# A change to a kernel

A Trainium2 kernel in Tile. Each change is traced through the code before it is run; then its result is given, and at the end why.

## The inputs

From the reference program:

~~~python
D_MODEL = 1024
BATCH = 1
SEQ = 2048
DEPTH = 1
DEC_BATCH = 8
DEC_SEQ = 4
PAST_LEN = 512
PAGE_SIZE = 128
MIX_WIDTH = D_MODEL
DIFF_WIDTH = MIX_WIDTH // 2
RET_WIDTH = MIX_WIDTH - DIFF_WIDTH
DIFF_V_DIM = 128
N_DIFF_HEADS = DIFF_WIDTH // DIFF_V_DIM
DIFF_QK_DIM = DIFF_V_DIM // 2
ROT_DIM = DIFF_QK_DIM // 4
ROPE_THETA = 500000.0
RET_V_DIM = 128
N_RET_HEADS = RET_WIDTH // RET_V_DIM
RET_QK_DIM = RET_V_DIM // 2
RET_THETA = 10000.0
RET_CHUNK = 128
Q_BLOCK = 128
D_FF = -(-8 * D_MODEL // (3 * 256)) * 256
NORM_EPS = 1e-6
SUBLN_EPS = 1e-5
SPLIT_SIZES = (
    N_DIFF_HEADS * 2 * DIFF_QK_DIM,
    N_DIFF_HEADS * 2 * DIFF_QK_DIM,
    N_DIFF_HEADS * DIFF_V_DIM,
    N_RET_HEADS * RET_QK_DIM,
    N_RET_HEADS * RET_QK_DIM,
    N_RET_HEADS * RET_V_DIM,
    RET_WIDTH,
)
IN_WIDTH = sum(SPLIT_SIZES)
SPLIT_POINTS = tuple(int(s) for s in np.cumsum(SPLIT_SIZES)[:-1])
kernel_name = 'hymba_diffattn_retnet_step'
_drawn_inputs = setup_inputs
def setup_inputs(seed: int = 0) -> dict:
    key = jax.random.key(seed)
    ks = jax.random.split(key, 16)
    n_pages = PAST_LEN // PAGE_SIZE
    n_used = DEC_BATCH * n_pages
    n_phys = n_used + max(1, n_used // 4)
    def normal(k, shape, scale):
        return jax.random.normal(k, shape, jnp.float32) * scale
    page_table = jax.random.permutation(ks[0], n_phys)[:n_used].reshape(DEC_BATCH, n_pages).astype(jnp.int32)
    return {
        'x_prompt': normal(ks[1], (BATCH, SEQ, D_MODEL), 1.0),
        'x_sample': normal(ks[2], (DEC_BATCH, DEC_SEQ, D_MODEL), 1.0),
        'cache_diff_k': normal(ks[3], (DEPTH, n_phys, PAGE_SIZE, N_DIFF_HEADS, 2, DIFF_QK_DIM), 1.0),
        'cache_diff_v': normal(ks[4], (DEPTH, n_phys, PAGE_SIZE, N_DIFF_HEADS, DIFF_V_DIM), 1.0),
        'state_ret': normal(ks[5], (DEPTH, DEC_BATCH, N_RET_HEADS, RET_QK_DIM, RET_V_DIM), 0.5),
        'page_table': page_table,
        'norm_mix_g': 1.0 + normal(ks[6], (DEPTH, D_MODEL), 0.02),
        'w_in': normal(ks[7], (DEPTH, D_MODEL, IN_WIDTH), D_MODEL ** -0.5),
        'diff_lambda': normal(ks[8], (DEPTH, 4, DIFF_QK_DIM), 0.1),
        'diff_subln_g': 1.0 + normal(ks[9], (DEPTH, DIFF_V_DIM), 0.02),
        'w_out': normal(ks[10], (DEPTH, MIX_WIDTH, D_MODEL), MIX_WIDTH ** -0.5),
        'norm_ffn_g': 1.0 + normal(ks[11], (DEPTH, D_MODEL), 0.02),
        'w_ffn_in': normal(ks[12], (DEPTH, D_MODEL, 2 * D_FF), D_MODEL ** -0.5),
        'w_ffn_out': normal(ks[13], (DEPTH, D_FF, D_MODEL), D_FF ** -0.5),
        'norm_final_g': 1.0 + normal(ks[14], (D_MODEL,), 0.02),
    }
def setup_inputs(seed=0):
    import zlib
    import numpy as np
    out = dict(_drawn_inputs(seed))
    spreads = {}
    factors = {'diff_subln_g': 4.954, 'norm_ffn_g': 4.475, 'norm_final_g': 2.864}
    for name, (base, spread) in spreads.items():
        noise = np.random.default_rng([zlib.crc32(name.encode()), seed]).standard_normal(out[name].shape)
        drawn = base * np.exp(spread * noise) if base else spread * noise
        out[name] = __import__('jax').numpy.asarray(drawn.astype(out[name].dtype))
    for name, factor in factors.items():
        out[name] = (out[name] * factor).astype(out[name].dtype)
    return out
~~~

## The kernel

This version passes the check below. Parts that the changes do not touch are left out, as marked.

~~~python
import math
from contextlib import ExitStack
from itertools import chain
import numpy as np
import concourse.bacc as bacc
import concourse.bass as bass
import concourse.tile as tile
from concourse import mybir
from concourse.bass_utils import run_bass_kernel_spmd
F32 = mybir.dt.float32
F32R = mybir.dt.float32r
BF16 = mybir.dt.bfloat16
I32 = mybir.dt.int32
AF = mybir.ActivationFunctionType
ALU = mybir.AluOpType
AX = mybir.AxisListType
PSUM = bass.MemoryType.PSUM
DRAM = bass.MemoryType.DRAM
P = 128
S = 2048
DB = 8
DT = 4
NS = DB * DT
T = S + NS
D = 1024
KT = D // P
NQ = S // P
NH = 4
DFF = 2816
NF = DFF // P
PAST = 512
NPG = PAST // P
EPS = 1e-6
SUB_EPS = 1e-5
LAM_INIT = 0.8 - 0.6 * math.exp(-0.3 * 0)
QK_SCALE = 0.125
def bc(ap, axis, shape):
    return ap.unsqueeze(axis).broadcast_to(shape)
class Step:
    def __init__(self, nc, tc, a):
        self.nc, self.tc, self.a = nc, tc, a
    def run(self):
        tc = self.tc
        with (
            tc.tile_pool(name="dram", bufs=1, space=DRAM) as dram,
            tc.tile_pool(name="const", bufs=1) as const,
        ):
            self.qk_d = dram.tile([2, NH, 2, 2, 64, S], F32R, name="qk_d")
            self.cat_d = dram.tile([T, D], F32, name="cat_d")
            self.v_d = dram.tile([S, NH * P], F32, name="v_d")
            self.x2_d = dram.tile([T, D], F32, name="x2_d")
            self.x2t_d = dram.tile([2, P, KT, T], F32R, name="x2t_d")
            self.constants(const)
            self.qs_t = const.tile([P, NH, NS], F32, name="qs_t")
            self.ks_t = const.tile([P, NH, NS], F32, name="ks_t")
            self.vs = const.tile([NS, NH * P], F32, name="vs")
            keep = tc.tile_pool(name="keep", bufs=1)
            kp = keep.__enter__()
            self.rot_s = kp.tile([NS, 8, 64], F32, name="rot_s")
            self.gate_s = kp.tile([NS, 512], F32, name="gate_s")
            self.rv_s = kp.tile([NS, 512], F32, name="rv_s")
# ... lines 62 to 64 left out
    def constants(self, pool):
        nc, a = self.nc, self.a
        def load(name, shape, dt=F32):
            t = pool.tile(shape, dt, name=name)
            nc.gpsimd.dma_start(t, a[name])
            return t
# ... lines 71 to 73 left out
        self.half = pool.tile([P, 8], F32, name="half")
        nc.vector.memset(self.half, -0.5)
        lamb = pool.tile([P, 4, 64], F32, name="lamb")
        nc.gpsimd.dma_start(lamb, a["lamb"].partition_broadcast(P))
        pr = pool.tile([P, 2, 64], F32, name="lampr")
        for j in range(2):
            nc.vector.tensor_tensor(pr[:, j], lamb[:, 2 * j], lamb[:, 2 * j + 1], ALU.mult)
        sm = pool.tile([P, 2], F32, name="lamsm")
        nc.vector.tensor_reduce(sm, pr, AX.X, ALU.add)
        ex = pool.tile([P, 2], F32, name="lamex")
        nc.scalar.activation(ex, sm, AF.Exp)
        self.neglam = pool.tile([P, 1], F32, name="neglam")
        nc.vector.tensor_tensor(self.neglam, ex[:, 1:2], ex[:, 0:1], ALU.subtract)
        nc.vector.tensor_scalar(self.neglam, self.neglam, LAM_INIT, None, ALU.subtract)
        self.gsub = pool.tile([P, P], F32, name="gsub")
        nc.gpsimd.dma_start(self.gsub, a["gsub"].partition_broadcast(P))
        nc.vector.tensor_scalar(self.gsub, self.gsub, 1.0 - LAM_INIT, None, ALU.mult)
    def rsqrt_mean(self, out, ss, n, eps, eng=None):
        nc = self.nc
        w = out.shape[-1]
        (eng or nc.vector).tensor_scalar(out, ss, 1.0 / n, eps, ALU.mult, ALU.add)
        nc.gpsimd.tensor_tensor(out, out, self.half[: out.shape[0], :w], ALU.pow)
    def split(self, hi, lo, src):
        nc = self.nc
        nc.scalar.copy(hi, src)
        nc.vector.tensor_tensor(lo, src, hi.bitcast(F32), ALU.subtract)
    def rope(self, out, x, t, m, off, width, units):
        nc, rp = self.nc, self.rope_t
        hw = width // 2
        tmp = self.rows.tile([P, units, width], F32, tag="rtmp", name="rtmp", bufs=1)
# ... lines 104 to 115 left out
    def projection(self):
        nc, tc, a = self.nc, self.tc, self.a
        order = (1, 2, 0, 3, 5, 4)
        with (
            tc.tile_pool(reuse_waits="tile", name="pa", bufs=1) as pa,
            tc.tile_pool(reuse_waits="tile", name="px", bufs=1) as px,
            tc.tile_pool(reuse_waits="tile", name="pw", bufs=1) as pw,
            tc.tile_pool(reuse_waits="tile", name="rows", bufs=2) as rows,
            tc.tile_pool(reuse_waits="tile", name="ps", bufs=1, space=PSUM) as ps,
        ):
            self.rows, self.ps = rows, ps
            gmix = pa.tile([P, KT], F32, name="gmix")
            nc.gpsimd.dma_start(gmix, a["gmix"])
            self.rope_t = pa.tile([P, NQ + 1, 160], F32, name="rope_t")
            nc.gpsimd.dma_start(self.rope_t, a["rope"])
            self.rmask = pa.tile([P, NH, P], F32, name="rmask")
            nc.gpsimd.dma_start(self.rmask, a["rmask"])
            self.rdec = pa.tile([P, 10], F32, name="rdec")
            nc.gpsimd.dma_start(self.rdec, a["rdec"])
            self.state = None
            for g in range(4):
# ... lines 137 to 139 left out
                def load_w(b, kp):
                    wr = pw.tile([P, 2, 512], F32, tag="wr", name="wr", bufs=2)
                    nc.sync.dma_start(wr, a["w_in"][b, :, 2 * kp : 2 * kp + 2, :])
                    wh = pw.tile([P, 2, 512], F32R, tag="wh", name="wh", bufs=6)
                    wl = pw.tile([P, 2, 512], F32R, tag="wl", name="wl", bufs=6)
                    self.split(wh, wl, wr)
                    wts[b, kp] = (wh, wl)
                for kp in range(KT // 2):
                    xr = px.tile([P, 2, 512], F32, tag="xr", name="xr", bufs=2)
                    nc.sync.dma_start(xr, a["xt"][:, 2 * kp : 2 * kp + 2, 512 * g : 512 * g + 512])
                    h = px.tile([P, 2, 512], F32R, tag="xh", name="xh", bufs=5)
                    l = px.tile([P, 2, 512], F32R, tag="xl", name="xl", bufs=5)
# ... lines 152 to 160 left out
                if g == 0:
                    xsr = px.tile([P, KT, NS], F32, name="xsr")
                    nc.sync.dma_start(xsr, a["xt"][:, :, S:])
                    xs = px.tile([P, KT, 2, NS], F32R, name="xs")
                    nc.vector.tensor_tensor(xsr, xsr, bc(gmix, 2, [P, KT, NS]), ALU.mult)
                    self.split(xs[:, :, 0], xs[:, :, 1], xsr)
                ss = rows.tile([P, 8], F32, tag="ss", name="ss", bufs=2)
                if g == 0:
                    nc.vector.memset(ss, 1.0)
                for i, t in enumerate(tiles):
                    m = NS if t == NQ else P
                    xrow = rows.tile([P, D], F32, tag="xrow", name="xrow", bufs=1)
                    nc.sync.dma_start(xrow[:m], a["xr"][P * t : P * t + m, :])
                    nc.scalar.activation(xrow[:m], xrow[:m], AF.Square, accum_out=ss[:m, i : i + 1])
                rstd = rows.tile([P, 8], F32, tag="rstd", name="rstd", bufs=2)
                rstd8 = rows.tile([P, 8], F32, tag="rstd8", name="rstd8", bufs=2)
# ... lines 177 to 180 left out
                for bi, b in enumerate(order):
# ... lines 182 to 184 left out
                    for i, t in enumerate(tiles):
                        m = NS if t == NQ else P
                        z = ps.tile([P, 512], F32, tag="z", name="z", bufs=3)
# ... lines 188 to 208 left out
                        elif b == 3:
                            raw = rows.tile([P, 2, 4, 64], F32, tag="rraw", name="rraw", bufs=1)
# ... lines 211 to 213 left out
                            rot = self.rot_s if t == NQ else rows.tile([P, 8, 64], F32, tag="rot", name="rot", bufs=4)
                            self.rope(rot[:m], raw[:m].rearrange("p a h d -> p (a h) d"), t, m, 32, 64, 8)
                            rqk[t] = rot
                        elif b == 5:
                            gt = self.gate_s if t == NQ else rows.tile([P, 512], F32, tag="gate", name="gate", bufs=4)
                            nc.scalar.activation(gt[:m], z[:m], AF.Silu, scale=r1)
                            gate[t] = gt
                        else:
                            rv = self.rv_s if t == NQ else rows.tile([P, 512], F32, tag="rv", name="rv", bufs=2)
# ... lines 223 to 225 left out
    def fold(self, pool, z, n):
        nc = self.nc
        zs = pool.tile([NS, n], F32, tag="zs", name="zs", bufs=1)
        nc.vector.tensor_copy(zs, z[NS : 2 * NS, :n])
        nc.vector.tensor_tensor(zs, z[:NS, :n], zs, ALU.add)
        return zs
    def put_qk(self, b, t, m, z, scale):
        nc, a, rows, ps = self.nc, self.a, self.rows, self.ps
        kr = rows.tile([P, 8, 64], F32, tag="krow", name="krow", bufs=2)
# ... lines 235 to 240 left out
        tp = ps.tile([P, NH, P], F32, tag="tp", name="tp", bufs=2)
# ... lines 242 to 247 left out
        if j == 0:
            self.qk_hi = rows.tile([P, NH, 512], F32R, tag="qkh", name="qkh", bufs=1)
            self.qk_lo = rows.tile([P, NH, 512], F32R, tag="qkl", name="qkl", bufs=1)
# ... lines 251 to 260 left out
    def rope_in_place(self, x, t, m):
        nc, rp, rows = self.nc, self.rope_t, self.rows
        tmp = rows.tile([P, 8, 16], F32, tag="rtmp0", name="rtmp0", bufs=2)
        cos, sin = rp[:m, t, 0:16], rp[:m, t, 16:32]
        nc.vector.tensor_tensor(tmp[:m, :, :8], x[:, :, 8:16], bc(sin[:, :8], 1, [m, 8, 8]), ALU.mult)
        nc.vector.tensor_tensor(tmp[:m, :, 8:], x[:, :, :8], bc(sin[:, 8:], 1, [m, 8, 8]), ALU.mult)
        nc.vector.tensor_tensor(x[:, :, :16], x[:, :, :16], bc(cos, 1, [m, 8, 16]), ALU.mult)
        nc.vector.tensor_tensor(x[:, :, :16], x[:, :, :16], tmp[:m], ALU.add)
    def put_v(self, t, m, z, scale):
        nc, a = self.nc, self.a
        if t == NQ:
            nc.scalar.activation(self.vs, z[:m], AF.Copy, scale=scale)
            nc.sync.dma_start(a["v_sample"], self.vs)
            return
        vr = self.rows.tile([P, 512], F32, tag="vrow", name="vrow", bufs=2)
        nc.scalar.activation(vr, z, AF.Copy, scale=scale)
        nc.sync.dma_start(a["v_prompt"][P * t : P * t + P, :], vr)
        nc.sync.dma_start(self.v_d[P * t : P * t + P, :], vr)
    def gated_out(self, m, o, gt, dst):
        nc, rows = self.nc, self.rows
        ss = rows.tile([P, NH], F32, tag="rss", name="rss", bufs=2)
        junk = rows.tile([P, P], F32, tag="rjunk", name="rjunk", bufs=1)
# ... lines 283 to 285 left out
        cat = rows.tile([P, 512], F32, tag="rcat", name="rcat", bufs=2)
        for h in range(NH):
            c = slice(P * h, P * h + P)
            nc.vector.scalar_tensor_tensor(
                cat[:m, c], o[:m, h, :], ss[:m, h : h + 1], gt[:m, c], ALU.mult, ALU.mult
            )
        nc.sync.dma_start(dst, cat[:m])
    def retention(self, t, rot, gt, rv):
        nc, a, rows, ps = self.nc, self.a, self.rows, self.ps
        flat = rot.rearrange("p u d -> p (u d)")
        tp = ps.tile([P, 4, P], F32, tag="tp", name="tp", bufs=2)
        for j in range(4):
            nc.tensor.transpose(tp[:, j, :], flat[:, P * j : P * j + P], self.ident)
        rt = rows.tile([P, 4, P], F32, tag="rt", name="rt", bufs=2)
        nc.vector.tensor_copy(rt, tp)
        sm = rows.tile([P, NH, P], F32, tag="sm", name="sm", bufs=2)
        ops = []
        for e in range(2):
            r = slice(64 * e, 64 * e + 64)
            sp = ps.tile([P, 2, P], F32, tag="r", name="sp", bufs=3)
            for j in range(2):
                nc.tensor.matmul(sp[:, j, :], rt[r, 2 + j, :], rt[r, j, :], start=True, stop=True)
            nc.vector.tensor_tensor(sm[:, e::2, :], sp, self.rmask[:, e::2, :], ALU.mult)
        for e in range(2):
            r = slice(64 * e, 64 * e + 64)
            op = ps.tile([P, 2, P], F32, tag="r", name="op", bufs=3)
            for j in range(2):
# ... lines 313 to 319 left out
        kd = rows.tile([P, NH, 64], F32, tag="kd", name="kd", bufs=2)
        nc.vector.tensor_tensor(kd, rot[:, 4:, :], bc(self.rdec[:, 4:8], 2, [P, NH, 64]), ALU.mult)
        up = ps.tile([P, 2, P], F32, tag="r", name="up", bufs=3)
        for h in range(NH):
            r = slice(64 * (h % 2), 64 * (h % 2) + 64)
            nc.tensor.matmul(up[r, h // 2, :], kd[:, h, :], rv[:, P * h : P * h + P], start=True, stop=True)
        st = rows.tile([P, 2, P], F32, tag="state", name="state", bufs=2)
        for j in range(2):
            if self.state is None:
                nc.vector.tensor_copy(st[:, j, :], up[:, j, :])
            else:
                nc.vector.scalar_tensor_tensor(
                    st[:, j, :], self.state[:, j, :], self.rdec[:, 8 + j : 9 + j], up[:, j, :], ALU.mult, ALU.add
                )
        self.state = st
        if t == NQ - 1:
            nc.sync.dma_start(a["ret_prompt"].rearrange("(j p) e -> p j e", p=P), st)
        o = rows.tile([P, NH, P], F32, tag="ro", name="ro", bufs=2)
        for e in range(2):
            nc.vector.tensor_tensor(
                o[:, e::2, :], ops[e], bc(self.rdec[:, e:4:2], 2, [P, 2, P]), ALU.mult
            )
        self.gated_out(P, o, gt, self.cat_d[P * t : P * t + P, 512:])
    def sample_retention(self, pool, ps):
        nc, a = self.nc, self.a
# ... lines 345 to 347 left out
        sr = pool.tile([P, 4, NH, P], F32, name="sr_state")
        nc.sync.dma_start(sr, a["state_ret"])
        bm = pool.tile([P, 4, NS], F32, name="bm")
        nc.sync.dma_start(bm, a["bmask_t"])
        bmr = pool.tile([NS, 8], F32, name="bmr")
        nc.sync.dma_start(bmr, a["bmask_r"])
        smask = pool.tile([NS, NH, NS], F32, name="smask")
        nc.sync.dma_start(smask, a["smask"])
        sdec = pool.tile([NS, 8], F32, name="sdec")
        nc.sync.dma_start(sdec, a["sdec"])
        dup = pool.tile([NS, 8, 2, 64], F32, name="dup")
        for j in range(2):
            nc.vector.tensor_copy(dup[:, :, j, :], rot[:m])
        tp = ps.tile([P, 8, NS], F32, tag="t", name="stp")
        for u in range(8):
            nc.tensor.transpose(tp[:, u, :], dup[:, u].rearrange("p a d -> p (a d)"), self.ident[:m, :m])
        rt = pool.tile([P, 8, NS], F32, name="srt")
        nc.vector.tensor_copy(rt, tp)
        yield
        sp = ps.tile([NS, NH, NS], F32, tag="t", name="ssp")
        for h in range(NH):
            nc.tensor.matmul(sp[:, h, :], rt[:64, 4 + h, :], rt[:64, h, :], start=True, stop=True)
        sm = pool.tile([NS, NH, NS], F32, name="ssm")
        nc.vector.tensor_tensor(sm, sp, smask, ALU.mult)
        qm = pool.tile([P, NH, 4, NS], F32, name="sqm")
        for h in range(NH):
            nc.vector.tensor_tensor(qm[:, h], bm, bc(rt[:, h, :], 1, [P, 4, NS]), ALU.mult)
        yield
        op = ps.tile([NS, NH, P], F32, tag="z", name="sop")
        for h in range(NH):
            nc.tensor.matmul(op[:, h, :], sm[:, h, :], rv[:m, P * h : P * h + P], start=True, stop=False)
            for j in range(4):
                nc.tensor.matmul(op[:, h, :], qm[:, h, j, :], sr[:, j, h, :], start=False, stop=j == 3)
            yield
        o = pool.tile([P, NH, P], F32, tag="ro", name="sro", bufs=1)
        nc.vector.tensor_tensor(o[:m], op, bc(sdec[:, 0:4], 2, [m, NH, P]), ALU.mult)
        self.gated_out(m, o, gt, self.cat_d[S:, 512:])
        yield
        kd = pool.tile([NS, NH, 2, 64], F32, name="skd")
        nc.vector.tensor_tensor(
# ... lines 388 to 392 left out
        for j in range(4):
            km = pool.tile([NS, NH, 2, 64], F32, tag="skm", name="skm", bufs=1)
# ... lines 395 to 398 left out
            up = ps.tile([P, NH, P], F32, tag="z", name="sup")
# ... lines 400 to 407 left out
            for h in range(NH):
                nc.vector.scalar_tensor_tensor(
                    sr[:, j, h, :], sr[:, j, h, :], float(self.gamma[h] ** DT), up[:, h, :], ALU.mult, ALU.add
                )
            yield
        nc.sync.dma_start(a["ret_sample"].rearrange("(j p) h e -> p j h e", p=P), sr)
    def decode(self, dc, ps):
        nc, a = self.nc, self.a
        pt = dc.tile([P, DB * NPG], I32, name="pt")
        nc.sync.dma_start(pt, a["pages"].partition_broadcast(P))
        ptf = dc.tile([P, DB * NPG], F32, name="ptf")
        nc.vector.tensor_copy(ptf, pt)
        piota = dc.tile([P, 1], F32, name="piota")
        nc.sync.dma_start(piota, a["piota"])
        nc.vector.tensor_scalar(ptf, ptf, float(P), piota, ALU.mult, ALU.add)
        idx = dc.tile([P, DB * NPG], I32, name="idx")
        nc.vector.tensor_copy(idx, ptf)
        dmask = dc.tile([P, 2, NS], F32, name="dmask")
        nc.sync.dma_start(dmask, a["dmask"])
        comb = dc.tile([P, P], F32, name="comb")
        nc.sync.dma_start(comb, a["comb"])
        dsel = dc.tile([P, 6], F32, name="dsel")
        nc.sync.dma_start(dsel, a["dsel"])
        coef = dc.tile([P, 1], F32, name="coef")
        nc.vector.scalar_tensor_tensor(coef, dsel[:, 1:2], self.neglam, dsel[:, 0:1], ALU.mult, ALU.add)
        qb = dc.tile([P, NH, DB, NS], F32, name="qb")
        nc.vector.memset(qb, 0.0)
        for h in range(NH):
            for mp in range(2):
                r = slice(64 * mp, 64 * mp + 64)
                c = 8 * h + 4 * mp
                nc.vector.tensor_copy(
                    qb[r, h, :, c : c + DT], self.qs_t[r, h, :].rearrange("p (b q) -> p b q", b=DB)
                )
        def page(src, b, j):
            pg = dc.tile([P, NH * P], F32, tag="pg", name="pg", bufs=8)
            nc.gpsimd.indirect_dma_start(
                out=pg,
                out_offset=None,
                in_=a[src],
                in_offset=bass.IndirectOffsetOnAxis(ap=idx[:, NPG * b + j : NPG * b + j + 1], axis=0),
            )
            return pg
        for half in range(2):
            bs = slice(4 * half, 4 * half + 4)
            sn = ps.tile([P, 512], F32, tag="t", name="dsn")
            for h in range(NH):
# ... lines 455 to 461 left out
            sm = dc.tile([P, NS], F32, tag="dsm", name="dsm", bufs=1)
            nc.vector.tensor_tensor(sm, sn[:, :NS], dmask[:, half, :], ALU.add)
            sp = ps.tile([P, NPG, P], F32, tag="z", name="dsp")
            for i in range(4):
                for j in range(NPG):
                    kg = page("kcache", 4 * half + i, j)
                    for h in range(NH):
# ... lines 469 to 474 left out
                        )
                    yield
            mx = dc.tile([P, 2], F32, tag="dmx", name="dmx", bufs=1)
            nc.vector.tensor_reduce(mx[:, 0:1], sp, AX.XY, ALU.max, negate=True)
            nc.vector.tensor_reduce(mx[:, 1:2], sm, AX.X, ALU.max, negate=True)
            yield
            mn = dc.tile([P, 1], F32, tag="dmn", name="dmn", bufs=1)
            nc.vector.tensor_tensor(mn, mx[:, 0:1], mx[:, 1:2], ALU.min)
            pr = dc.tile([P, PAST + NS], F32, tag="dpr", name="dpr", bufs=1)
            sums = dc.tile([P, 2], F32, tag="dsum", name="dsum", bufs=1)
# ... lines 485 to 487 left out
            nc.scalar.activation(pr[:, PAST:], sm, AF.Exp, bias=mn, accum_out=sums[:, 1:2])
            yield
            k = dc.tile([P, 1], F32, tag="dk", name="dk", bufs=1)
            nc.vector.tensor_tensor(k, sums[:, 0:1], sums[:, 1:2], ALU.add)
            nc.vector.reciprocal(k, k)
            nc.vector.tensor_tensor(k, k, coef, ALU.mult)
            nc.vector.tensor_scalar(pr, pr, k, None, ALU.mult)
            yield
            at = dc.tile([P, NPG, P], F32, tag="dat", name="dat", bufs=1)
            atn = dc.tile([NS, P], F32, tag="datn", name="datn", bufs=1)
            tp = ps.tile([P, NPG, P], F32, tag="t", name="dtp")
            for j in range(NPG):
                nc.tensor.matmul(tp[:, j, :], pr[:, P * j : P * j + P], comb, start=True, stop=True)
            tn = ps.tile([NS, P], F32, tag="t", name="dtn")
            nc.tensor.matmul(tn, pr[:, PAST:], comb, start=True, stop=True)
            nc.scalar.copy(at, tp)
            nc.vector.tensor_copy(atn, tn)
            yield
            op = ps.tile([P, NH, P], F32, tag="z", name="dop")
            nc.tensor.matmul(op.rearrange("p h e -> p (h e)"), atn, self.vs, start=True, stop=False)
            for i in range(4):
                r = slice(32 * i, 32 * i + 32)
                for j in range(NPG):
                    vg = page("vcache", 4 * half + i, j)
                    nc.tensor.matmul(
                        op[r].rearrange("p h e -> p (h e)"), at[:, j, r], vg, start=False, stop=j == NPG - 1
                    )
                    yield
            od = dc.tile([P, P], F32, tag="dod", name="dod", bufs=1)
            nc.vector.tensor_scalar(od, op[:, 0, :], dsel[:, 2:3], None, ALU.mult)
            for h in range(1, NH):
                nc.vector.scalar_tensor_tensor(od, op[:, h, :], dsel[:, 2 + h : 3 + h], od, ALU.mult, ALU.add)
            ss = dc.tile([P, 1], F32, tag="dss", name="dss", bufs=1)
            junk = dc.tile([P, P], F32, tag="djunk", name="djunk", bufs=1)
            nc.scalar.activation(junk, od, AF.Square, accum_out=ss)
            yield
            self.rsqrt_mean(ss, ss, P, SUB_EPS, nc.gpsimd)
            yield
            oc = dc.tile([P, P], F32, tag="doc", name="doc", bufs=2)
            nc.vector.scalar_tensor_tensor(oc, od, ss, self.gsub, ALU.mult, ALU.mult)
            for i in range(4):
                t0 = S + DT * (4 * half + i)
                for h in range(NH):
                    nc.sync.dma_start(
                        self.cat_d[t0 : t0 + DT, P * h : P * h + P],
                        oc[32 * i + DT * h : 32 * i + DT * h + DT, :],
                    )
            yield
    def mixer(self, keep):
        tc = self.tc
        ordered = {mybir.EngineType.PE, mybir.EngineType.Activation, mybir.EngineType.DVE}
        with ExitStack() as left, ExitStack() as right:
            psc = left.enter_context(tc.tile_pool(reuse_waits="tile", name="psc", bufs=2, space=PSUM))
            for key, space in (("aq", None), ("aw", None), ("psa", PSUM)):
                kw = {"space": space} if space else {}
                pool = tc.tile_pool(reuse_waits="tile", name=key, bufs=2, side="right", **kw)
                setattr(self, key, right.enter_context(pool))
            self.psc = psc
            self.parts, self.prev, self.late = [], None, []
            with tc.manual_schedule(engines=ordered):
                with tc.tile_pool(reuse_waits="tile", name="sret", bufs=1) as sret:
                    tag = _Tag(psc, {"z": 1, "t": 2})
                    self.attend(0, chain(self.sample_retention(sret, tag), self.decode(sret, tag)), 104)
                keep.__exit__(None, None, None)
                cw = left.enter_context(tc.tile_pool(reuse_waits="tile", name="cw", bufs=1))
                cr = left.enter_context(tc.tile_pool(reuse_waits="tile", name="cr", bufs=1))
                for g in range(1, 4):
                    tiles = list(range(4 * g - 4, 4 * g)) + ([NQ] if g == 1 else [])
                    fill, n = self.out_rows(cr, psc, tiles, 1), 12 * len(tiles)
                    if g == 1:
                        fill, n = chain(self.load_w_out(cw, cr), fill), n + KT
                    self.attend(g, fill, n)
                self.drain()
            right.close()
            with (
                tc.tile_pool(reuse_waits="tile", name="ct", bufs=1, side="right") as ct,
                tc.tile_pool(reuse_waits="tile", name="pst", bufs=1, space=PSUM, side="right") as pst,
            ):
                for _ in self.out_rows(ct, pst, range(12, 16), 2):
                    pass
    def load_head(self, g, h):
        nc, aq = self.nc, self.aq
        ks, vs, qs = [], [], []
        def keys(c):
            k = aq.tile([P, 2, 512], F32R, tag="kst", name="kst", bufs=6)
            nc.gpsimd.dma_start(
                k, self.qk_d[1, h].rearrange("m s d t -> (s d) m t")[:, :, 512 * c : 512 * c + 512]
            )
            ks.append(k)
            v = aq.tile([P, 4, P], F32, tag="vv", name="vv", bufs=6)
            nc.sync.dma_start(
                v, self.v_d.rearrange("(n p) c -> p n c", p=P)[:, 4 * c : 4 * c + 4, P * h : P * h + P]
            )
            vs.append(v)
        keys(0)
        for u in range(2):
            q = aq.tile([P, 4, 256], F32R, tag="qd", name="qd", bufs=3)
            t0 = 512 * g + 256 * u
            for s in range(2):
                nc.gpsimd.dma_start(
                    q[64 * s : 64 * s + 64],
                    self.qk_d[0, h].rearrange("m c d t -> d (m c) t")[:, :, t0 : t0 + 256],
                )
            qs.append(q)
        for c in range(1, g + 1):
            keys(c)
        return ks, vs, qs
    def attend(self, g, fill, pieces):
        units = [(h, i) for h in range(NH) for i in range(4 * g, 4 * g + 4)]
        done = 0
        nxt = self.load_head(g, 0)
        for n, (h, i) in enumerate(units):
            if i == 4 * g:
                head = nxt
                if h + 1 < NH:
                    nxt = self.load_head(g, h + 1)
            st = {"i": i, "h": h, "head": head, "p": [], "mx": []}
            st["sum"] = self.aw.tile([P, 4], F32, tag="sum", name="sum", bufs=4)
            for mp in range(2):
                self.scores(st, mp)
                self.flush()
                if mp == 0 and self.prev:
                    self.combine(self.prev)
                part = self.parts.pop(0) if self.parts else None
                ats = self.turns(*part) if part else None
                self.exps(st, mp)
                if mp == 0 and self.prev:
                    self.push(self.prev)
                want = (2 * n + mp + 1) * pieces / (2.0 * len(units))
                while done < want:
                    next(fill, None)
                    done += 1
                if part:
                    self.values(*part, ats)
            self.prev = st
        for _ in fill:
            pass
    def push(self, st):
        nb = st["i"] + 1
        cut = min(nb, (nb + 7) // 8 * 4)
        self.parts += [(st, 0, cut), (st, cut, nb)]
    def flush(self):
        for f in self.late:
            f()
        self.late = []
    def drain(self):
        self.combine(self.prev)
        self.push(self.prev)
        for part in self.parts:
            self.values(*part, self.turns(*part))
            self.flush()
    def scores(self, st, mp):
        nc, aw, ps = self.nc, self.aw, self.psa
        i = st["i"]
        ks, _, qs = st["head"]
        q = qs[(i % 4) // 2]
        nk = P * (i + 1)
        sl = slice(P * (i % 2), P * (i % 2) + P)
        nch = (nk + 1023) // 1024
        mx = aw.tile([P, 2], F32, tag="mx", name="mx", bufs=4)
        chunks = []
        for c in range(nch):
            w = min(1024, nk - 1024 * c)
            sp = ps.tile([P, 1024], F32, tag="s", name="sp", bufs=2)
            for o in range(0, w, 512):
                n = min(512, w - o)
                nn = 256 if n == 128 else n
                k = ks[2 * c + o // 512][:, mp, :nn]
                last = c == nch - 1 and o + 512 >= w
                nc.tensor.matmul(sp[:, o : o + nn], q[:, 2 * mp, sl], k, start=True, stop=False)
                if last:
                    nc.tensor.matmul(sp[:, w - P : w], self.identb, self.maskb, start=False, stop=False)
                nc.tensor.matmul(sp[:, o : o + nn], q[:, 2 * mp + 1, sl], k, start=False, stop=True)
            nc.vector.tensor_reduce(mx[:, c : c + 1], sp[:, :w], AX.X, ALU.max, negate=True)
            chunks.append((sp, w))
        mn = mx[:, 0:1]
        if nch > 1:
            mn = aw.tile([P, 1], F32, tag="mn", name="mn", bufs=4)
            nc.vector.tensor_tensor(mn, mx[:, 0:1], mx[:, 1:2], ALU.min)
        st["mx"] = (chunks, mn)
    def exps(self, st, mp):
        nc, aw = self.nc, self.aw
        chunks, mn = st["mx"]
        ptiles = []
        for c, (sp, w) in enumerate(chunks):
            p = aw.tile([P, 1024], F32, tag=f"p{mp}", name=f"p{mp}", bufs=(5, 3)[mp])
            nc.scalar.activation(
                p[:, :w], sp[:, :w], AF.Exp, bias=mn, accum_out=st["sum"][:, 2 * c + mp : 2 * c + mp + 1]
            )
            ptiles.append((p, w))
        st["p"].append(ptiles)
    def combine(self, st):
# ... lines 680 to 685 left out
        r = aw.tile([P, 2], F32, tag="rs", name="rs", bufs=3)
        nc.vector.reciprocal(r, sm)
        c = aw.tile([P, 1], F32, tag="cs", name="cs", bufs=3)
# ... lines 689 to 692 left out
    def turns(self, st, lo, hi):
        nc, aw = self.nc, self.aw
        pt, ats = st["p"][0], []
        for b0 in range(lo, hi, 4):
            nb = min(4, hi - b0)
            tp = self.psc.tile([P, 4, P], F32, tag="t", name="atp", bufs=2)
            for j in range(nb):
                b = b0 + j
                nc.tensor.transpose(tp[:, j, :], pt[b // 8][0][:, P * (b % 8) : P * (b % 8) + P], self.ident)
            at = aw.tile([P, 4, P], F32, tag="at", name="at", bufs=3)
# ... lines 703 to 705 left out
    def values(self, st, lo, hi, ats):
        vs = st["head"][1]
        if lo == 0:
            st["o"] = self.psa.tile([P, P], F32, tag="o", name="op", bufs=1)
        for b in range(lo, hi):
            self.nc.tensor.matmul(
                st["o"],
                ats[(b - lo) // 4][:, (b - lo) % 4, :],
                vs[b // 4][:, b % 4, :],
                start=b == 0,
                stop=b == st["i"],
            )
        if hi == st["i"] + 1 and hi > lo:
            self.finish(st)
    def finish(self, st):
        nc, aw = self.nc, self.aw
        h, i = st["h"], st["i"]
        o = aw.tile([P, P], F32, tag="os", name="os", bufs=2)
        nc.scalar.activation(o, st["o"], AF.Copy, scale=st["r"][:, 0:1])
        ss = aw.tile([P, 1], F32, tag="ss", name="ss", bufs=3)
        junk = aw.tile([P, P], F32, tag="junk", name="junk", bufs=2)
        nc.scalar.activation(junk, o, AF.Square, accum_out=ss)
        self.rsqrt_mean(ss, ss, P, SUB_EPS, nc.gpsimd)
        def write():
            nc.vector.scalar_tensor_tensor(junk, o, ss, self.gsub, ALU.mult, ALU.mult)
            nc.sync.dma_start(self.cat_d[P * i : P * i + P, P * h : P * h + P], junk)
        self.late.append(write)
    def load_w_out(self, cw, cr):
        nc, a = self.nc, self.a
        self.gf = cw.tile([P, D], F32, name="gf")
        nc.sync.dma_start(self.gf, a["gffn"].partition_broadcast(P))
        self.woh, self.wol = [], []
        for k in range(KT):
            wr = cr.tile([P, D], F32, tag="cat", name="wor", bufs=2)
            nc.sync.dma_start(wr, a["w_out"][:, k, :])
            h = cw.tile([P, D], F32R, name=f"woh{k}")
            l = cw.tile([P, D], F32R, name=f"wol{k}")
            yield
            self.split(h, l, wr)
            self.woh.append(h)
            self.wol.append(l)
    def turn(self, ps, src, m, q, hi, lo):
        nc = self.nc
        tp = ps.tile([P, 4, P], F32, tag="t", name="ctp", bufs=2)
        for j in range(4):
            c = P * (4 * q + j)
            nc.tensor.transpose(tp[:, j, :m], src[:m, c : c + P], self.ident[:m, :m])
        self.split(hi[:, 4 * q : 4 * q + 4, :m], lo[:, 4 * q : 4 * q + 4, :m], tp[:, :, :m])
    def out_rows(self, cr, ps, tiles, bufs):
        nc, a = self.nc, self.a
        for t in tiles:
            m = NS if t == NQ else P
            mm = 2 * NS if t == NQ else P
            rs = slice(P * t, P * t + m)
            cat = cr.tile([P, D], F32, tag="cat", name="cat", bufs=2)
            nc.sync.dma_start(cat[:m], self.cat_d[rs, :])
            x = cr.tile([P, D], F32, tag="xres", name="xres", bufs=2)
            nc.sync.dma_start(x[:m], a["xr"][rs, :])
            if t == NQ:
                both = cr.tile([P, KT, 2, NS], F32R, tag="chi", name="both_s", bufs=bufs)
                hi, lo = both[:, :, 0], both[:, :, 1]
            else:
                hi = cr.tile([P, KT, P], F32R, tag="chi", name="chi", bufs=bufs)
                lo = cr.tile([P, KT, P], F32R, tag="clo", name="clo", bufs=bufs)
            for q in range(2):
                self.turn(ps, cat, m, q, hi, lo)
                yield
            for n in range(2):
                z = ps.tile([P, 512], F32, tag="z", name="cz", bufs=2 * bufs - 1)
                c = slice(512 * n, 512 * n + 512)
                for k in range(KT):
                    wh, wl = self.woh[k][:, c], self.wol[k][:, c]
                    if t == NQ:
                        lhs = both[:, k].rearrange("p c q -> p (c q)")
                        nc.tensor.matmul(z[:mm], lhs, wh, start=k == 0, stop=False)
                        nc.tensor.matmul(z[:mm], lhs, wl, start=False, stop=k == KT - 1)
                    else:
                        nc.tensor.matmul(z, hi[:, k], wh, start=k == 0, stop=False)
                        nc.tensor.matmul(z, lo[:, k], wh, start=False, stop=False)
                        nc.tensor.matmul(z, hi[:, k], wl, start=False, stop=k == KT - 1)
                    if k % 2 and k < KT - 1:
                        yield
                nc.vector.tensor_tensor(x[:m, c], z[:m], x[:m, c], ALU.add)
                if t == NQ:
                    nc.vector.tensor_tensor(x[:m, c], z[m:mm], x[:m, c], ALU.add)
                yield
            nc.sync.dma_start(self.x2_d[rs, :], x[:m])
            ss = cr.tile([P, 1], F32, tag="css", name="css", bufs=2)
            xn = cr.tile([P, D], F32, tag="xn", name="xn", bufs=bufs)
            nc.scalar.activation(xn[:m], x[:m], AF.Square, accum_out=ss[:m])
            self.rsqrt_mean(ss[:m], ss[:m], D, EPS, nc.gpsimd)
            yield
            nc.vector.scalar_tensor_tensor(xn[:m], x[:m], ss[:m], self.gf[:m], ALU.mult, ALU.mult)
            hi = cr.tile([P, KT, P], F32R, tag="xhi", name="xhi", bufs=bufs)
            lo = cr.tile([P, KT, P], F32R, tag="xlo", name="xlo", bufs=bufs)
            for q in range(2):
                self.turn(ps, xn, m, q, hi, lo)
            for s, src in ((0, hi), (1, lo)):
                nc.gpsimd.dma_start(self.x2t_d[s, :, :, rs], src[:, :, :m])
            yield
    def ffn(self):
        tc = self.tc
        with (
            tc.tile_pool(reuse_waits="tile", name="fx", bufs=1, side="right") as fx,
            tc.tile_pool(reuse_waits="tile", name="fw", bufs=2, side="right") as fw,
            tc.tile_pool(reuse_waits="tile", name="psf", bufs=8, space=PSUM) as ps,
        ):
            self.fx, self.fw, self.psf = fx, fw, ps
            for g in range(4):
                hts = self.ffn_in(g)
                with tc.tile_pool(reuse_waits="tile", name="fo", bufs=2) as fo:
                    self.ffn_out(g, fo, hts)
    def ffn_in(self, g):
        nc, a, fx, fw, ps = self.nc, self.a, self.fx, self.fw, self.psf
        t0 = 512 * g
        nt = T - t0 if g == 3 else 512
        cut = [(0, 512)] if nt == 512 else [(0, nt // 2), (nt // 2, nt)]
        xs = [[], []]
        for kp in range(4):
            for s in range(2):
                x = fx.tile([P, 2, 544], F32R, tag=f"fx{s}{kp}", name=f"fx{s}{kp}", bufs=1)
                nc.gpsimd.dma_start(x[:, :, :nt], self.x2t_d[s, :, 2 * kp : 2 * kp + 2, t0 : t0 + nt])
                xs[s].append(x)
        hts = []
        for f in range(NF):
            gu = []
            for s in range(2):
                wr = fw.tile([P, KT, P], F32, tag="fwr", name="fwr", bufs=3)
                nc.sync.dma_start(wr, a["w_ffn_in"][f, s])
                wh = fw.tile([P, KT, P], F32R, tag="fwh", name="fwh", bufs=3)
                wl = fw.tile([P, KT, P], F32R, tag="fwl", name="fwl", bufs=3)
                self.split(wh, wl, wr)
                pss = [ps.tile([P, 512], F32, tag="ps", name="fps") for _ in cut]
# ... lines 839 to 848 left out
            ht = fx.tile([P, 544], F32, tag=f"ht{f}", name=f"ht{f}", bufs=1)
            for gp, up, (c0, c1) in zip(gu[0], gu[1], cut):
                sg = fw.tile([P, 512], F32, tag="sg", name="sg", bufs=2)
# ... lines 852 to 855 left out
    def ffn_out(self, g, fo, hts):
        nc, a, ps = self.nc, self.a, self.psf
        t0 = 512 * g
        sample = g == 3
        gfin = fo.tile([P, D], F32, name="gfin")
        nc.sync.dma_start(gfin, a["gfin"].partition_broadcast(P))
        tiles = [(i, P) for i in range(4)] + ([(4, NS)] if sample else [])
        x3 = []
        for i, m in tiles:
            x = fo.tile([P, D], F32, tag="x3", name="x3", bufs=5)
            nc.sync.dma_start(x[:m], self.x2_d[t0 + P * i : t0 + P * i + m, :])
            x3.append(x)
        for n in range(2):
            c = slice(512 * n, 512 * n + 512)
            outs = [ps.tile([P, 512], F32, tag="ps", name="fps") for _ in tiles]
            for f in range(NF):
                vr = fo.tile([P, 512], F32, tag="vr", name="vr", bufs=4)
                nc.sync.dma_start(vr, a["w_ffn_out"][f, :, c])
                vh = fo.tile([P, 512], F32R, tag="vh", name="vh", bufs=3)
                vl = fo.tile([P, 512], F32R, tag="vl", name="vl", bufs=3)
                self.split(vh, vl, vr)
                hh = fo.tile([P, 512], F32R, tag="hh", name="hh", bufs=3)
                hl = fo.tile([P, 512], F32R, tag="hl", name="hl", bufs=3)
                self.split(hh, hl, hts[f][:, :512])
                if sample:
                    hs = fo.tile([P, 2, NS], F32R, tag="hs", name="hs", bufs=3)
                    self.split(hs[:, 0], hs[:, 1], hts[f][:, 512:])
                for o, (i, m) in zip(outs, tiles):
                    if m == NS:
                        lhs = hs.rearrange("p c q -> p (c q)")
                        nc.tensor.matmul(o[: 2 * m], lhs, vh, start=f == 0, stop=False)
                        nc.tensor.matmul(o[: 2 * m], lhs, vl, start=False, stop=f == NF - 1)
                        continue
                    sl = slice(P * i, P * i + m)
                    nc.tensor.matmul(o[:m], hh[:, sl], vh, start=f == 0, stop=False)
                    nc.tensor.matmul(o[:m], hl[:, sl], vh, start=False, stop=False)
                    nc.tensor.matmul(o[:m], hh[:, sl], vl, start=False, stop=f == NF - 1)
            for o, x, (i, m) in zip(outs, x3, tiles):
                nc.vector.tensor_tensor(x[:m, c], o[:m], x[:m, c], ALU.add)
                if m == NS:
                    nc.vector.tensor_tensor(x[:m, c], o[m : 2 * m], x[:m, c], ALU.add)
        for x, (i, m) in zip(x3, tiles):
            ss = fo.tile([P, 1], F32, tag="fss", name="fss", bufs=3)
            y = fo.tile([P, D], F32, tag="y", name="y", bufs=2)
            nc.scalar.activation(y[:m], x[:m], AF.Square, accum_out=ss[:m])
            self.rsqrt_mean(ss[:m], ss[:m], D, EPS)
            nc.vector.scalar_tensor_tensor(y[:m], x[:m], ss[:m], gfin[:m], ALU.mult, ALU.mult)
            r0 = t0 + P * i
            dst = a["y_sample"] if r0 == S else a["y_prompt"][r0 : r0 + m, :]
            nc.sync.dma_start(dst, y[:m])
class _Tag:
    def __init__(self, pool, bufs):
        self.pool, self.bufs = pool, bufs
    def tile(self, shape, dt, tag, name):
        return self.pool.tile(shape, dt, tag=tag, name=name, bufs=self.bufs[tag])
def tables():
# ... lines 912 to 948 left out
    i, rest = p // 32, p % 32
    hh, mm, qq = rest // 8, (rest // 4) % 2, rest % 4
    dm = np.zeros((P, 2, NS), f)
    for half in range(2):
# ... lines 953 to 958 left out
    ds = np.zeros((P, 6), f)
    ds[:, 0] = mm == 0
    ds[:, 1] = mm == 1
    for h in range(NH):
        ds[:, 2 + h] = (rest < 16) & (rest // 4 == h)
# ... lines 964 to 966 left out
def kernel(**inputs):
# ... lines 968 to 970 left out
    x = np.concatenate([v["x_prompt"].reshape(S, D), v["x_sample"].reshape(NS, D)], axis=0)
    arrays["xr"] = x
    arrays["xt"] = x.T.reshape(KT, P, T).transpose(1, 0, 2)
    arrays["w_in"] = v["w_in"][0].reshape(KT, P, 6, 512).transpose(2, 1, 0, 3)
# ... lines 975 to 996 left out
    aps = {
        k: nc.dram_tensor(k, z.shape, mybir.dt.from_np(z.dtype), kind="ExternalInput").ap()
# ... lines 999 to 1010 left out
    for k, s in outs.items():
        aps[k] = nc.dram_tensor(k, s, F32, kind="ExternalOutput").ap()
# ... lines 1013 to 1028 left out
~~~

## The check

Each version is built for the chip and then run in the instruction-level simulator with its race detector on. The run must end, and the outputs must be finite and agree with the reference within bounds. A version can fail by a data race, a semaphore race, a deadlock, NaN or inf, wrong values, a read of memory that it has not written, or a refusal by the build. The simulator fills memory that was never written with NaN and refuses most reads of bytes that still belong to an earlier tile. Tile gives a tile its slot at its first write; tiles of one tag take their slots in the order in which the code first writes them, while other ready work may be reordered; a deadlock over slots is found when the kernel is built.

## Change 1, to the kernel above

~~~diff
--- before.py
+++ after.py
@@ -547,16 +547,13 @@
             with tc.manual_schedule(engines=ordered):
                 with tc.tile_pool(reuse_waits="tile", name="sret", bufs=1) as sret:
                     tag = _Tag(psc, {"z": 1, "t": 2})
-                    self.attend(0, chain(self.sample_retention(sret, tag), self.decode(sret, tag)), 104)
+                    self.attend(0, 8, chain(self.sample_retention(sret, tag), self.decode(sret, tag)), 104)
                 keep.__exit__(None, None, None)
                 cw = left.enter_context(tc.tile_pool(reuse_waits="tile", name="cw", bufs=1))
                 cr = left.enter_context(tc.tile_pool(reuse_waits="tile", name="cr", bufs=1))
-                for g in range(1, 4):
-                    tiles = list(range(4 * g - 4, 4 * g)) + ([NQ] if g == 1 else [])
-                    fill, n = self.out_rows(cr, psc, tiles, 1), 12 * len(tiles)
-                    if g == 1:
-                        fill, n = chain(self.load_w_out(cw, cr), fill), n + KT
-                    self.attend(g, fill, n)
+                fill = chain(self.load_w_out(cw, cr), self.out_rows(cr, psc, [NQ, 0, 1, 2, 3, 4, 5], 1))
+                self.attend(8, 12, fill, KT + 7 * 11)
+                self.attend(12, 16, self.out_rows(cr, psc, range(6, 12), 1), 6 * 11)
                 self.drain()
             right.close()
             with (
@@ -565,11 +562,11 @@
             ):
                 for _ in self.out_rows(ct, pst, range(12, 16), 2):
                     pass
-    def load_head(self, g, h):
+    def load_head(self, lo, hi, h):
         nc, aq = self.nc, self.aq
         ks, vs, qs = [], [], []
         def keys(c):
-            k = aq.tile([P, 2, 512], F32R, tag="kst", name="kst", bufs=6)
+            k = aq.tile([P, 2, 512], F32R, tag="kst", name="kst", bufs=8)
             nc.gpsimd.dma_start(
                 k, self.qk_d[1, h].rearrange("m s d t -> (s d) m t")[:, :, 512 * c : 512 * c + 512]
             )
@@ -580,28 +577,29 @@
             )
             vs.append(v)
         keys(0)
-        for u in range(2):
-            q = aq.tile([P, 4, 256], F32R, tag="qd", name="qd", bufs=3)
-            t0 = 512 * g + 256 * u
+        for u in range((hi - lo) // 2):
+            q = aq.tile([P, 4, 256], F32R, tag="qd", name="qd", bufs=4)
+            t0 = P * lo + 256 * u
             for s in range(2):
                 nc.gpsimd.dma_start(
                     q[64 * s : 64 * s + 64],
                     self.qk_d[0, h].rearrange("m c d t -> d (m c) t")[:, :, t0 : t0 + 256],
                 )
             qs.append(q)
-        for c in range(1, g + 1):
-            keys(c)
+            if u == 1:
+                for c in range(1, hi // 4):
+                    keys(c)
         return ks, vs, qs
-    def attend(self, g, fill, pieces):
-        units = [(h, i) for h in range(NH) for i in range(4 * g, 4 * g + 4)]
+    def attend(self, lo, hi, fill, pieces):
+        units = [(h, i) for h in range(NH) for i in range(lo, hi)]
         done = 0
-        nxt = self.load_head(g, 0)
+        nxt = self.load_head(lo, hi, 0)
         for n, (h, i) in enumerate(units):
-            if i == 4 * g:
+            if i == lo:
                 head = nxt
                 if h + 1 < NH:
-                    nxt = self.load_head(g, h + 1)
-            st = {"i": i, "h": h, "head": head, "p": [], "mx": []}
+                    nxt = self.load_head(lo, hi, h + 1)
+            st = {"i": i, "h": h, "q": (i - lo) // 2, "head": head, "p": [], "mx": []}
             st["sum"] = self.aw.tile([P, 4], F32, tag="sum", name="sum", bufs=4)
             for mp in range(2):
                 self.scores(st, mp)
@@ -640,7 +638,7 @@
         nc, aw, ps = self.nc, self.aw, self.psa
         i = st["i"]
         ks, _, qs = st["head"]
-        q = qs[(i % 4) // 2]
+        q = qs[st["q"]]
         nk = P * (i + 1)
         sl = slice(P * (i % 2), P * (i % 2) + P)
         nch = (nk + 1023) // 1024
@@ -753,23 +751,48 @@
         self.split(hi[:, 4 * q : 4 * q + 4, :m], lo[:, 4 * q : 4 * q + 4, :m], tp[:, :, :m])
     def out_rows(self, cr, ps, tiles, bufs):
         nc, a = self.nc, self.a
-        for t in tiles:
+        loaded, turned = {}, {}
+        after = None
+        tiles = list(tiles)
+        def load(t):
             m = NS if t == NQ else P
-            mm = 2 * NS if t == NQ else P
-            rs = slice(P * t, P * t + m)
             cat = cr.tile([P, D], F32, tag="cat", name="cat", bufs=2)
-            nc.sync.dma_start(cat[:m], self.cat_d[rs, :])
+            nc.sync.dma_start(cat[:m], self.cat_d[P * t : P * t + m, :])
             x = cr.tile([P, D], F32, tag="xres", name="xres", bufs=2)
-            nc.sync.dma_start(x[:m], a["xr"][rs, :])
+            nc.sync.dma_start(x[:m], a["xr"][P * t : P * t + m, :])
+            loaded[t] = (cat, x)
+        def prepare(t):
+            m = NS if t == NQ else P
             if t == NQ:
                 both = cr.tile([P, KT, 2, NS], F32R, tag="chi", name="both_s", bufs=bufs)
                 hi, lo = both[:, :, 0], both[:, :, 1]
             else:
+                both = None
                 hi = cr.tile([P, KT, P], F32R, tag="chi", name="chi", bufs=bufs)
                 lo = cr.tile([P, KT, P], F32R, tag="clo", name="clo", bufs=bufs)
             for q in range(2):
-                self.turn(ps, cat, m, q, hi, lo)
+                self.turn(ps, loaded[t][0], m, q, hi, lo)
+            turned[t] = (both, hi, lo)
+        def finish(t, xn):
+            m = NS if t == NQ else P
+            hi = cr.tile([P, KT, P], F32R, tag="chi", name="xhi", bufs=bufs)
+            lo = cr.tile([P, KT, P], F32R, tag="clo", name="xlo", bufs=bufs)
+            for q in range(2):
+                self.turn(ps, xn, m, q, hi, lo)
+            for s, src in ((0, hi), (1, lo)):
+                nc.gpsimd.dma_start(self.x2t_d[s, :, :, P * t : P * t + m], src[:, :, :m])
+        load(tiles[0])
+        for idx, t in enumerate(tiles):
+            m = NS if t == NQ else P
+            mm = 2 * NS if t == NQ else P
+            more = idx + 1 < len(tiles)
+            if more:
+                load(tiles[idx + 1])
+            if t not in turned:
+                prepare(t)
                 yield
+            both, hi, lo = turned.pop(t)
+            x = loaded.pop(t)[1]
             for n in range(2):
                 z = ps.tile([P, 512], F32, tag="z", name="cz", bufs=2 * bufs - 1)
                 c = slice(512 * n, 512 * n + 512)
@@ -788,21 +811,22 @@
                 nc.vector.tensor_tensor(x[:m, c], z[:m], x[:m, c], ALU.add)
                 if t == NQ:
                     nc.vector.tensor_tensor(x[:m, c], z[m:mm], x[:m, c], ALU.add)
+                if n == 0:
+                    if after:
+                        finish(*after)
+                    if more and bufs > 1:
+                        prepare(tiles[idx + 1])
                 yield
-            nc.sync.dma_start(self.x2_d[rs, :], x[:m])
+            nc.sync.dma_start(self.x2_d[P * t : P * t + m, :], x[:m])
             ss = cr.tile([P, 1], F32, tag="css", name="css", bufs=2)
-            xn = cr.tile([P, D], F32, tag="xn", name="xn", bufs=bufs)
+            xn = cr.tile([P, D], F32, tag="xn", name="xn", bufs=1)
             nc.scalar.activation(xn[:m], x[:m], AF.Square, accum_out=ss[:m])
             self.rsqrt_mean(ss[:m], ss[:m], D, EPS, nc.gpsimd)
             yield
             nc.vector.scalar_tensor_tensor(xn[:m], x[:m], ss[:m], self.gf[:m], ALU.mult, ALU.mult)
-            hi = cr.tile([P, KT, P], F32R, tag="xhi", name="xhi", bufs=bufs)
-            lo = cr.tile([P, KT, P], F32R, tag="xlo", name="xlo", bufs=bufs)
-            for q in range(2):
-                self.turn(ps, xn, m, q, hi, lo)
-            for s, src in ((0, hi), (1, lo)):
-                nc.gpsimd.dma_start(self.x2t_d[s, :, :, rs], src[:, :, :m])
-            yield
+            after = (t, xn)
+            yield
+        finish(*after)
     def ffn(self):
         tc = self.tc
         with (
~~~

### Trace

1. Hunks in order.
- `mixer`: groups are now units 0..7, 8..11 and 12..15. The fill for 8..11 is `load_w_out` plus `out_rows` of `[NQ, 0..5]`, 85 pieces; the fill for 12..15 is tiles 6..11, 66 pieces.
- `load_head`: `kst` goes from 6 to 8 slots and `qd` from 3 to 4; up to four q tiles per head.
- `attend`/`scores`: bounds `lo, hi`, and the q index is kept in `st["q"]`.
- `out_rows`: helpers `load`, `prepare`, `finish`. The tags `xhi`/`xlo` are gone, and their tiles now use `chi`/`clo`. `xn` has 1 slot. The turn of the normalised rows is delayed into the next tile, after its `n == 0` half.

2. q indices. For `attend(0, 8)`, `range((hi - lo) // 2)` gives u = 0..3; unit 0 uses `qs[0]` and unit 7 uses `qs[3]`. For 8..11, `t0 = 1024 + 256u`, and unit 11 uses `qs[1]`, columns 128..255, which are rows 1408..1535. For 12..15, unit 15 also uses `qs[1]`. Keys: `hi // 4` is 2, 3, 4, so the chunks 0..1, 0..2, 0..3 exist, and `ks[2 * c + o // 512]` stays in range. The indices are correct.

3. Can the four `qd` slots block head 1 of the first group? Its q0 needs head 0's q0, last read by the scores of unit 1; its q3 needs unit 7. All of these reads precede head 1's scores. The loads are on gpsimd and sync, which are not in `ordered = {PE, Activation, DVE}`, so other ready work can pass them. No cycle arises here.

4. Are the rows of `cat_d` written before `load` reads them? When `attend(0, 8)` ends, unit (3,5) has had both parts popped, and its `write` was flushed in unit (3,7) at mp = 1. Rows 6 and 7 come in the next call and are not loaded until the third. In the third call, unit (3,11) flushes in unit n = 1, while `load(11)` happens in tile 10's turn, around piece 45. Sample rows are complete because `for _ in fill` empties `decode`. The order in the code is right, and `cat_d` is a tile, so the dependency is tracked.

5. Space in the `cw`/`cr` phase, in bytes. `aq`: 8*4096 + 6*2048 + 4*4096 = 61440. `aw`: 20480 + 12288 + 6144 + 1024 + 1024, plus about 768 of small tiles, is 41728. `cw`: 17*4096 = 69632. `cr`: `cat` 2, `xres` 2, `chi`, `clo`, `xn` make 7*4096 + 64 = 28736. Printed constants: 5248. Total 206784 against about 212992 (208 KiB usable, by the Trainium skill's SBUF page). The identities and mask are in omitted lines of `constants`; three tiles of 512 bytes would leave about 4.6 KB. The exact total cannot be formed, but nothing printed exceeds the limit.

6. PSUM: `psc` has z 1 and t 2, and `psa` has s 2 of two banks and o 1: 3 + 4 + 1 = 8 banks. In the tail, `pst` has z 3 and t 2, plus 3 from `psc`, again 8. Unchanged.

7. Lifetimes in `out_rows` with `bufs = 1`. First trip, t = NQ: `prepare` writes `both` in the only `chi` slot; both halves of n read it; `after` is None, so no `finish`. Then `xn` is written and `after = (NQ, xn)`. The slot is free once the last n = 1 matmul of NQ has run.

8. Second trip, t = 0. `prepare(0)` writes `hi` in the `chi` slot and `lo` in the `clo` slot. The n = 0 matmuls read them, and DVE adds z into x. Then `finish(*after)` runs:
`hi = cr.tile([P, KT, P], F32R, tag="chi", name="xhi", bufs=bufs)`.
Its first write is `nc.scalar.copy(hi, src)` in `split`. Who still needs the old `chi` tile? `both, hi, lo = turned.pop(t)` are the operands of `nc.tensor.matmul(z, hi[:, k], wh, ...)` for n = 1, k = 0..7, which come later in the code. The names inside `finish` are local, so those matmuls really do use the tile 0 tensor. With one slot, the copy must wait for the n = 1, k = 7 matmuls.

9. Could PE reach those matmuls while Activation waits? The `finish` transposes take two `ctp` tiles, tag `t`, the only two slots in `psc`. PE can write both. Neither is released: `split` needs the Activation copy, and its DVE subtract also reads that copy's result.

10. Does attention work stand in between? Pieces: 8 for `load_w_out`, 11 for NQ, then tile 0: 20 for prepare, 21..23 for k pairs, 24 containing `finish`. The n = 1 matmuls are in pieces 25..28. The quota is 85/32 = 2.656 pieces per half unit: step 9 ends at 24, step 10 at 27, step 11 at 28. So between `finish` and k = 7, `attend` emits two half units of attention.

11. PE order after piece 24: `values`, then step 10's `scores`, then `turns`, whose transposes write `self.psc.tile(..., tag="t", name="atp", bufs=2)`. A part is pending there, since for nb = 9..12 the cut is 8 and both parts are nonempty. Both t slots belong to the unfinished `ctp` tiles, so PE stops. It is in the ordered set, so pieces 25..28 cannot move ahead. Activation waits for k = 7 on PE, DVE for Activation, and PE for a t slot. Independently, later `scores` need s slots that `exps` on the blocked Activation queue must release. The cycle closes on every permitted schedule, because all three engines keep code order.

12. Remaining place: the tail with `bufs = 2`. `finish` can take the second `chi` slot, and `prepare` of the next tile reuses it after the DMAs of `xhi`. With no manual order there, no cycle is evident. `xn` with one slot is safe, since `finish` reads it before the next tile's `Square` write.

13. Weighing: indices, DRAM order and PSUM banks close, and space fits by the printed lines. The shared single `chi`/`clo` slot, demanded by `finish` while tile 0's n = 1 matmuls still hold it, is certain and found when slots are assigned at build. The forecast is a deadlock.

Verdict before the run: it deadlocks (chance of passing: 4 in 100).

### Result

The version deadlocked.

~~~text
DeadlockException: Deadlock detected!
Tile vv_7874 (needed by I-7875, InstDMACopy from kernel.py::575) is waiting for a slot of tag 'vv' (without tag= or offset=, a tile's tag is its name) of pool 'aq' (bufs=6); all of that tag's slots are held by vv_7364, vv_7374, vv_7378, vv_7382, vv_7392, vv_7396.
Tile qd_8418 (needed by I-8419, InstDMACopy from kernel.py::584) is waiting for a slot of tag 'qd' (without tag= or offset=, a tile's tag is its name) of pool 'aq' (bufs=4); all of that tag's slots are held by qd_7384, qd_7387, qd_7876, qd_7879.
Tile kst_8428 (needed by I-8429, InstDMACopy from kernel.py::570) is waiting for a slot of tag 'kst' (without tag= or offset=, a tile's tag is its name) of pool 'aq' (bufs=8); all of that tag's slots are held by kst_7380, kst_7390, kst_7394, kst_7872, kst_7882, kst_7886, kst_8414, kst_8424.
Tile xres_8119 (needed by I-8120, InstDMACopy from kernel.py::762) is waiting for a slot of tag 'xres' (without tag= or offset=, a tile's tag is its name) of pool 'cr' (bufs=2); all of that tag's slots are held by xres_7604, xres_7832.
Tile cat_8378 (needed by I-8379, InstDMACopy from kernel.py::760) is waiting for a slot of tag 'cat' (without tag= or offset=, a tile's tag is its name) of pool 'cr' (bufs=2); all of that tag's slots are held by cat_7830, cat_8117.
Tile xhi_7935 (needed by I-7942, InstTensorCopy from kernel.py::98) is waiting for a slot of tag 'chi' of pool 'cr' (bufs=1); all of that tag's slots are held by chi_7834.
Tile atp_7979 (needed by I-7980, InstMatmult from kernel.py::699) is waiting for a slot of tag 't' of pool 'psc' (bufs=2); all of that tag's slots are held by ctp_7937, ctp_7944.
If the tiles on a line above must be live at the same time, raise bufs= for their tag or give some of them another tag.
  line 1037, in kernel: with tile.TileContext(nc, schedule_with_timeline_sim=True) as tc:
~~~

## Trying a fix

Steps 8 to 11 found it: xhi_7935 waits for the one chi slot, held by chi_7834, while ctp_7937 and ctp_7944 keep atp_7979 from a t slot. A repair must place finish after the n = 1 matmuls; separate xhi/xlo tags would add 8192 bytes, exceeding step 5's space.

~~~diff
--- before.py
+++ after.py
@@ -812,9 +812,8 @@
                 if t == NQ:
                     nc.vector.tensor_tensor(x[:m, c], z[m:mm], x[:m, c], ALU.add)
-                if n == 0:
-                    if after:
-                        finish(*after)
-                    if more and bufs > 1:
-                        prepare(tiles[idx + 1])
+                if n == 1 and after:
+                    finish(*after)
+                if n == 0 and more and bufs > 1:
+                    prepare(tiles[idx + 1])
                 yield
             nc.sync.dma_start(self.x2_d[P * t : P * t + m, :], x[:m])
~~~

At n = 1 every reader of the current chi and clo tiles precedes finish on PE, so the copies get their slots and the ctp tiles drain. xn is still read before the next Square write. In the tail, chi alternates between the prepared and the normalised tile within two slots. Piece counts and space stay the same. The risk is a later fault in the regrouped loads, which the early deadlock hid. Chance of passing: 85 in 100.

The patched version passed the check.

The run confirms that `finish` after the `n == 1` matmuls cures the fault; a chip run was not made. The try's "must place" is too strong: by the printed lines a call before `prepare(t)`, or own tags with `kst` back at 6 slots, would break this cycle as well. Own tags with `kst` back at 6 slots were not run. The patch gives up the turn between the halves. In the two-slot tail that move was not tested alone, so its need there is not proven.

## Why change 1 failed

A one-slot tag cannot serve a new tile before the old tile's last reader. That wait alone does not close a cycle. Here the readers of the old `chi` tile, the `n == 1` matmuls, stand on PE behind the `atp` transposes of attention. Those transposes need a `t` slot, and both slots are held by the `ctp` tiles of `finish`, which are released only after the copies into `xhi` and the subtracts that follow. `manual_schedule(engines=ordered)` keeps PE from passing the transposes. Before the change two things protected these lines: the rows in `xn` were turned only after both halves of their own tile, and the result went into the separate tags `xhi` and `xlo`.

On a chip. The build stops while the instructions are being ordered, so no program exists and nothing reaches a chip.

The trace in hindsight. The forecast was right, and steps 8 to 11 decided it. One number in step 10 is false: "step 11 at 28". The quota is 11 * 85 / 32 = 29.2, so that half unit ends at piece 30; piece 28 falls inside it, and the two intervening half units stand. Step 11's second route, over the `s` slots, is not named by the message. Step 5 rested partly on left-out lines for the mask and identities; the patched version adds no tile and passed, so the space was enough. The tail order that step 12 describes was not run: in the patched version `prepare` of the next tile comes before `finish` there.

To carry over. When a change delays work into the middle of the next iteration and merges its buffers into that iteration's one-slot tag, check whether the current tile still has readers later in a manually ordered engine stream, and which PSUM slots the delayed work holds meanwhile.
